# A change to a kernel

A Trainium2 kernel in raw Bass. Each change is traced through the code before it is run; then its result is given, and at the end why.

## The inputs

From the reference program:

~~~python
D_MODEL = 1024
BATCH = 1
SEQ = 256
DEPTH = 2
F32 = jnp.float32
EPS = 1e-6
MEM_LEN = 256
MAX_POS_OFFSET = 1024
SSM_WIDTH = 512
SSM_GROUP = 16
SSM_GROUPS = SSM_WIDTH // SSM_GROUP
SSM_STATE = 64
DT_MIN = 1e-3
DT_MAX = 1e-1
ATT_HEAD_DIM = 64
ATT_SLOTS = 4
DIL_PAIRS = ((128, 1), (512, 4), (2048, 16))
N_DIL = len(DIL_PAIRS)
ATT_HEADS = ATT_SLOTS * N_DIL
ATT_WIDTH = ATT_HEADS * ATT_HEAD_DIM
ATT_OUT = ATT_SLOTS * ATT_HEAD_DIM
BLOCK = 128
ROPE_THETA = 10000.0
X_HEADS = 4
X_HEAD_DIM = 128
X_WIDTH = X_HEADS * X_HEAD_DIM
N_BRANCH = 3
IN_COLS = SSM_WIDTH + 3 * ATT_WIDTH + X_WIDTH + N_BRANCH * D_MODEL
D_FF = 2816
N_EXPERTS = 8
TOP_K = 2
D_FF_EXPERT = 3584
N_DENSE = (DEPTH + 1) // 2
N_MOE = DEPTH // 2
kernel_name = 'hybrid_s5_dilated_memory_moe_block'
~~~

The reference program's inputs, by name, type and shape:

~~~text
x: float32 [1, 256, 1024]
mem: float32 [1, 256, 1024]
positions: int32 [1, 256]
norm_mix: float32 [2, 1024]
w_in: float32 [2, 1024, 6400]
ssm_a_re: float32 [2, 32, 64]
ssm_a_im: float32 [2, 32, 64]
ssm_log_dt: float32 [2, 32]
ssm_b_re: float32 [2, 32, 64, 16]
ssm_b_im: float32 [2, 32, 64, 16]
ssm_c_re: float32 [2, 32, 16, 64]
ssm_c_im: float32 [2, 32, 16, 64]
ssm_d: float32 [2, 512]
ssm_w_glu: float32 [2, 512, 1024]
w_ssm_out: float32 [2, 512, 1024]
att_q_norm: float32 [2, 64]
att_k_norm: float32 [2, 64]
w_att_out: float32 [2, 256, 1024]
norm_mem: float32 [2, 1024]
w_mem_kv: float32 [2, 1024, 1024]
mem_q_norm: float32 [2, 128]
mem_k_norm: float32 [2, 128]
w_mem_out: float32 [2, 512, 1024]
w_o: float32 [2, 1024, 1024]
norm_ffn: float32 [2, 1024]
ffn_w_gate: float32 [1, 1024, 2816]
ffn_w_up: float32 [1, 1024, 2816]
ffn_w_down: float32 [1, 2816, 1024]
moe_w_router: float32 [1, 1024, 8]
moe_w_gate: float32 [1, 8, 1024, 3584]
moe_w_up: float32 [1, 8, 1024, 3584]
moe_w_down: float32 [1, 8, 3584, 1024]
~~~

## The kernel

This version passes the check below. Parts that the changes do not touch are left out, as marked.

~~~python
import math
from contextlib import ExitStack
import numpy as np
import concourse.bass as bass
from concourse import mybir
F32 = mybir.dt.float32
F32R = mybir.dt.float32r
I32 = mybir.dt.int32
ALU = mybir.AluOpType
ACT = mybir.ActivationFunctionType
AX = mybir.AxisListType
P = 128
BANK = 512
# ... lines 14 to 21 left out
def decoder_trunk(nc, x_in, mem_in, positions, norm_mix, w_in, a_re, a_im, log_dt, b_re, b_im,
# ... lines 23 to 25 left out
    _, SEQ, D = x_in.shape
    MEM = mem_in.shape[1]
    L = norm_mix.shape[0]
    C = SEQ // P
    KD = D // P
# ... lines 31 to 41 left out
    SPAN = 128
# ... lines 43 to 50 left out
    NE = router.shape[2]
# ... lines 52 to 54 left out
    KT = TILE // BANK
# ... lines 56 to 58 left out
    KV_TILES, IN_FULL = 4, COLS // BANK
    MIX_TILES = KV_TILES + 2 * IN_FULL + 1 + 2 + 2 + 1 + 2 + 4
    NF = FF // 256
    FFN_TILES = 3 * NF
# ... lines 63 to 68 left out
    def sem(name):
        if name not in sems:
            sems[name] = ctx.enter_context(nc.semaphore(name))
        return sems[name]
    def buffers(stack):
        return lambda name, shape, dt=F32: stack.enter_context(nc.sbuf_tensor(name, shape, dt))
    with ctx:
        sb = buffers(ctx)
        ps = ctx.enter_context(nc.psum_tensor("ps", [P, 8, BANK], F32))
# ... lines 78 to 83 left out
        h_hi = renamed("h_hi", [P, C, D], F32R)
# ... lines 85 to 90 left out
        with ExitStack() as idle_ring:
            aT_last = buffers(idle_ring)("aT_last", [P, 2, BANK], F32R)
            h_lo = buffers(idle_ring)("h_lo", [P, C, D], F32R)
            xe = buffers(idle_ring)("xe", [P, KD, 2 * P])
# ... lines 95 to 97 left out
        ones = sb("ones", [P, P])
        before = sb("before", [P, P])
        ramp_i = sb("ramp_i", [P, SEQ], I32)
        ramp = sb("ramp", [P, SEQ])
# ... lines 102 to 104 left out
        gains = par[:, 0:3 * L * KD].rearrange("p (i l k) -> p i l k", i=3, l=L)
        dsk = par[:, 3 * L * KD:3 * L * KD + L * KS].rearrange("p (l q) -> p l q", l=L)
        gmq = par[:, NPAR - 2 * L:NPAR].rearrange("p (g l) -> p l g", g=2)
        ss = sb("ss", [P, 4])
        rs = sb("rs", [P, 4])
# ... lines 110 to 182 left out
        ffn = ExitStack()
        fb = buffers(ffn)
        hi = fb("hi", [P, H, TILE], F32R)
        lo = fb("lo", [P, H, TILE], F32R)
        aT_hi = fb("aT_hi", [P, BANK], F32R)
        aT_lo = fb("aT_lo", [P, BANK], F32R)
        gate_act = fb("gate_act", [P, BANK])
        act_out = fb("act_out", [P, BANK])
        dense_only = ExitStack()
# ... lines 192 to 198 stand in the diff
        y_lo = fb("y_lo", [P, D], F32R)
        disp_plain = renamed("disp_plain", [P, C, 2, P], F32)
        disp = fb("disp", [P, C, 2, P], F32R)
        dispT = fb("dispT", [P, C * P], F32R)
# ... lines 203 to 209 stand in the diff
        most = fb("most", [P, 1], I32)
        ffn.close()
        TURNS = MOE_TILES // RM
        def expert_tile(p):
            return ring_e[:, p % RM, :] if p % RM < RM - 1 else hT[:].rearrange("p k t -> p (k t)")
# ... lines 215 to 217 left out
        def spread(a, axis, n):
            a = a.unsqueeze(axis)
            shape = list(a.shape)
            shape[axis] = n
            return a.to_broadcast(shape)
# ... lines 223 to 278 left out
        COL_TILES = 2 + IN_FULL + 1 + 2 + 1 + 3 * 2 + 2
# ... lines 280 to 303 left out
            return sem(name), count + l * {"columns_done": COL_TILES}.get(name, MIDDLE)
# ... lines 305 to 323 left out
        def batches_to(l, name):
            n = KD // 2 + l * sum(b for _, b in BATCHES)
            for key, b in BATCHES:
                n += 0 if l > 0 and key in ("ssm", "b", "b2", "c") else b
                if key == name:
                    return n
# ... lines 330 to 360 left out
                        sp.wait_ge(sem(name), count + (0 if n < BASE[1] + R else {"columns_done": COL_TILES}.get(name, MIDDLE)))
# ... lines 362 to 439 left out
            sp.wait_ge(sem("routed"), 1)
# ... lines 441 to 449 left out
        def _(pool):
            built = sem("pool_chain")
            n = [0]
            def chain(ins):
                n[0] += 1
                ins.then_inc(built, 1)
                pool.wait_ge(built, n[0])
# ... lines 457 to 524 left out
            for c in range(C):
                chain(nc.gpsimd.memset(gmask(c, 0), 0.0))
                chain(nc.gpsimd.affine_select(out=gmask(c, 0), in_=gmask(c, 0), compare_op=ALU.is_ge, fill=NEG,
                                              base=SPAN - c * P, pattern=[[1, (c + 1) * P]], channel_multiplier=-1))
            pool.wait_ge(sem("grid_ready"), 1)
            for c in range(C):
                for g in range(NG):
                    last = nc.gpsimd.affine_select(out=gmask(c, g), in_=gmask(c, g), compare_op=ALU.is_ge, fill=NEG,
                                                   base=c * P, pattern=[[-1, (c + 1) * P]], channel_multiplier=1)
# ... lines 534 to 544 left out
            rsqrt_mean(rs[:, 0:C], ss[:, 0:C], D, (sem("mem_squared"), 1), sem("mem_rs"))
            for l in range(L):
                if l == 0:
                    second_input(0)
                rsqrt_mean(rs[:, 2:2 + C], ss[:, 2:2 + C], D, (sem("x_squared"), 2 * l + 1), sem("x_rs"))
# ... lines 550 to 552 left out
                for v in range(NV):
                    if l == 0 and v == 1:
                        pool.wait_ge(sem("rope_ready"), 1)
                        pool.wait_ge(params, 16 * 2 * L)
# ... lines 557 to 560 left out
                    if v == 3 and l == 0:
                        pool.wait_ge(sem("qk_squared"), 1)
                        chain(nc.gpsimd.tensor_scalar(flat(rqk), flat(rqk), 1.0 / HD, EPS, ALU.mult, ALU.add))
                        for heads, done in ((slice(0, HEADS), "q_rs"), (slice(HEADS, 2 * HEADS), "qk_rs")):
                            nc.gpsimd.tensor_tensor(rqk2[:, :, heads], rqk[:, :, heads],
                                                    half_neg[:, 0:C * HEADS].rearrange("p (c h) -> p c h", c=C),
                                                    ALU.pow).then_inc(sem(done), 1)
# ... lines 568 to 570 left out
                        continue
                    w = wv[v % 2]
                    pool.wait_ge(sem("states_turned"), NV * l + v + 1)
                    nc.gpsimd.tensor_tensor(w[:, :, 0, :], wc[:, :, 0, :], wp[:, :, 1, :], ALU.subtract)
                    nc.gpsimd.tensor_tensor(w[:, :, 1, :], wc[:, :, 1, :], wp[:, :, 0, :], ALU.add).then_inc(
# ... lines 576 to 581 stand in the diff
                    ssm_zeros(1)
                    second_input(1)
                    second_output(1)
                    rotary_gains(1)
        @block.tensor
        def _(pe):
# ... lines 588 to 615 left out
            def part(n, i, tiles, lhs, k_tile, width=BANK, between=None):
                pair = 2 * (acc[0] % 2)
                if acc[0] >= 2 and i == 0:
                    pe.wait_ge(sem("columns_used"), acc[0] - 1)
                w_hi, w_lo = split_weights(n + i, width, 1)
                for c in range(C):
# ... lines 622 to 628 left out
                                             first, end)
                    if c == 0 and between is not None:
                        between()
                if i < tiles - 1:
                    last.then_inc(sem("middle_tiles_used"), 1)
# ... lines 634 to 640 stand in the diff
                w_hi, w_lo = split_weights(n + 2 * i + half)
                for c in range(C):
                    for k in range(KT):
# ... lines 644 to 649 stand in the diff
            def block_pairs(src, k0, k1, wait):
                for k in range(k0, k1, 2):
                    batch([src[:, c, (k + i) * P:(k + i + 1) * P] for i in range(2) for c in range(C)], wait)
            def mixer(l):
                n = BASE[l]
# ... lines 655 to 672 left out
                block_pairs(x, 0, KD, (sem("x_loaded"), 16) if l == 0 else (sem("x_ready"), 1))
# ... lines 674 to 678 left out
                pe.wait_ge(sem("transposed_used"), batches_to(l, "h"))
# ... lines 680 to 693 left out
                    pe.wait_ge(sem("columns_used"), acc[0])
# ... lines 695 to 712 left out
                def rotated_input(v):
# ... lines 714 to 719 left out
                    for r in range(2):
                        col = SEQ + r * HALF
                        for late in range(2):
                            for s, j in enumerate(visit_groups(v)):
                                o = 32 * s
                                u = step_of(uT[o:o + 32, j // 4, :], "p (k m) -> p m k")
                                if late:
                                    last = nc.tensor.matmul(ps[:, 4 + s, col + 1:col + HALF], bT2[o:o + 32, j // 4, r, :],
                                                            u[:, 1, 0:HALF - 1], start=False, stop=True,
                                                            skip_group_check=True)
# ... lines 730 to 733 left out
                def direct_output(v):
                    if v < NV - 1:
                        pe.wait_ge(sem("bu_used"), NV * l + v + 2)
                    nc.tensor.matmul(step_of(ps[:, 6 + v % 2, 0:SEQ], "p (k m) -> p m k")[:, 1, :], mT[:, v, :],
                                     step_of(uT[:, v, :], "p (k m) -> p m k")[:, 1, :], start=True, stop=False,
                                     skip_group_check=True)
# ... lines 740 to 779 left out
                    head_blocks(z, MQ0, XH, (sem("columns_used"), all_columns))
# ... lines 781 to 827 left out
                        pe.wait_ge(sem("columns_used"), acc[0] - 1)
# ... lines 829 to 838 left out
                        last.then_inc(sem("columns_done"), 1)
# ... lines 840 to 862 left out
                            pe.wait_ge(sem("columns_used"), acc[0] - 1)
# ... lines 864 to 870 left out
                            last.then_inc(sem("columns_done"), 1)
                            narrow = narrow_rows(0)
                        elif t == "out":
                            pe.wait_ge(sem("columns_used"), COL_TILES * l + SOUT_COL)
# ... lines 875 to 885 left out
                pe.wait_ge(sem("transposed_used"), batches_to(l, "att_out"))
                w_hi, w_lo = split_weights(n + 2, D)
                for half in range(2):
                    pair = 2 * (acc[0] % 2)
                    pe.wait_ge(sem("columns_used"), acc[0] - 1)
# ... lines 891 to 897 left out
                    last.then_inc(sem("columns_done"), 1)
                pe.wait_ge(sem("transposed_used"), batches_to(l, "mem_out"))
                part(n + 3, 0, 1, omT, KS)
                part(n + 4, 0, 1, omT, KS, between=lambda: block_pairs(merged, 0, KT, (sem("merged_ready"), 2 * l + 1)))
                n += 5
                pe.wait_ge(sem("transposed_used"), batches_to(l, "mem_out") + 2)
                out_half_part(n, 0, 0)
                block_pairs(merged, KT, KD, (sem("merged_ready"), 2 * l + 2))
# ... lines 906 to 912 stand in the diff
                return (hi[:, m % H, :].rearrange("p (k n) -> p k n", n=width),
                        lo[:, m % H, :].rearrange("p (k n) -> p k n", n=width))
            def dense():
                def hidden(m, half, shift=0, between=None, bank=0):
# ... lines 917 to 952 left out
                hidden(0, 0, between=lambda: block_pairs(x, KT, KD, (sem("x_mixed"), 1)))
# ... lines 954 to 983 left out
                step(NF - 1, 3 * (NF - 2), NF)
                down(NF, FFN_TILES - 1, 0, False, True, lhs=(end_hi, end_lo))
            def experts():
                def keep_busy(count):
# ... lines 988 to 1017 stand in the diff
                            for c in range(C):
                                last = nc.tensor.matmul(o, part_[:, c, k * P:(k + 1) * P],
                                                        disp[:, c].rearrange("p i s -> p (i s)"),
                                                        start=i == 0 and c == 0, stop=i == 1 and c == C - 1,
                                                        skip_group_check=True)
                    last.then_inc(sem("gathered"), 1)
                def hidden(bank, m, shift, expert_=None):
                    for i in range(2):
                        if expert_ is not None:
                            pe.wait_ge(sem("xe_ready"), 2 * expert_ + 1 + i)
# ... lines 1028 to 1061 left out
                def expert(pair, odd, last_one):
# ... lines 1063 to 1072 left out
                    def step(f, shift, first, between=None, gathers=None):
# ... lines 1074 to 1076 left out
                        if gathers == 1:
                            pe.wait_ge(sem("xe_scaled"), 2 * pair + 3)
# ... lines 1079 to 1092 left out
                    for c, half in ADD_BY_HALVES if last_one else ADD_BY_ROWS:
                        if (c, half) == (0, 0) and last_one:
                            pe.wait_ge(sem("y_half_ready"), e // NE + 1)
                        elif c == 0 and half == (1 if last_one else 0):
                            pe.wait_ge(sem("y_ready"), e + 1)
                        t = slice(c * P, (c + 1) * P)
                        o = ps[:, ADD_BANKS[2 * c + half], :]
                        d = slice(half * BANK, (half + 1) * BANK)
                        nc.tensor.matmul(o, dispT[:, t], y_hi[:, d], start=True, stop=False)
                        nc.tensor.matmul(o, dispT[:, t], y_lo[:, d], start=False, stop=True).then_inc(
# ... lines 1103 to 1121 stand in the diff
                    else:
                        gather(pair0, 0)
                        gather(pair0, 1, 4)
                    gate_first(2 * pair0)
                    if pair0 == 0:
                        for p in range(NE // 2 - 1):
                            expert(p, 0, False)
                            expert(p, 1, False)
                    else:
                        with pe.Fori(0, NE // 2 - 1) as p:
                            expert(p + pair0, 0, False)
                            expert(p + pair0, 1, False)
                    expert(NE // 2 - 1 + pair0, 0, False)
                    expert(NE // 2 - 1 + pair0, 1, True)
                one_pass(0)
                pe.wait_ge(sem("routed"), 1)
# ... lines 1138 to 1146 left out
        def _(act):
            emptied = [0]
            cols = [0]
# ... lines 1150 to 1175 left out
                act.wait_ge(sem("columns_done"), cols[0] + 1)
# ... lines 1177 to 1188 left out
                last.then_inc(sem("columns_used"), 1)
            def sum_squares(slot, src, done, junk=h):
                for c in range(C):
                    last = nc.scalar.activation(junk[:, c, 0:D], src[:, c, :], ACT.Square,
                                                accum_out=ss[:, slot + c:slot + c + 1])
                last.then_inc(sem(done), 1)
# ... lines 1195 to 1216 left out
            def mixer(l):
                if l > 0:
                    act.wait_ge(sem("x_ready"), l)
                if l == 0:
# ... lines 1221 to 1223 left out
                    for q in range(0, KD, 2):
# ... lines 1225 to 1228 left out
                        for i in range(2):
                            last = nc.scalar.activation(xT_hi[:, q + i, :], b[:, i * SEQ:(i + 1) * SEQ], ACT.Copy,
                                                        scale=gains[:, 1, 0, q + i:q + i + 1])
# ... lines 1232 to 1244 left out
                def input_transposed():
                    for q in range(0, KD, 2):
                        act.wait_ge(sem("transposed"), emptied[0] + 1)
                        b = ps[:, 4 + emptied[0] % 4, :]
                        for i in range(2):
                            last = nc.scalar.activation(in_hi[:, q + i, :], b[:, i * SEQ:(i + 1) * SEQ], ACT.Copy,
                                                        scale=gains[:, 0, l, q + i:q + i + 1])
# ... lines 1252 to 1255 left out
                    act.wait_ge(sem("columns_done"), cols[0] + 1)
# ... lines 1257 to 1260 left out
                    last.then_inc(sem("columns_used"), 1)
# ... lines 1262 to 1347 left out
                        act.wait_ge(sem("columns_used"), cols[0])
# ... lines 1349 to 1401 left out
                for s in range(UNITS + 2):
# ... lines 1403 to 1413 left out
                    elif s < UNITS:
                        c, hd = (s - ATT_UNITS) // 2, (s - ATT_UNITS) % 2 * 2
                        act.wait_ge(sem("max_ready"), UNITS * l + s + 1)
                        for i in range(2):
                            last = nc.scalar.activation(
                                pr[:, s % 2, i * MEM:(i + 1) * MEM], ps[:, 4, i * MEM:(i + 1) * MEM], ACT.Exp,
                                scale=scale_mq[:, c, hd + i:hd + i + 1], bias=rm[:, 0, c, hd + i:hd + i + 1],
                                accum_out=rm[:, 1, c, hd + i:hd + i + 1])
# ... lines 1422 to 1428 left out
                                act.wait_ge(sem("columns_done"), cols[0] + 1)
                                act.wait_ge(sem("columns_used"), cols[0])
                                pair = 2 * (cols[0] % 2)
                                nc.scalar.activation(sig, ps[:, pair:pair + 2, :], ACT.Sigmoid).then_inc(
                                    sem("columns_used"), 1)
                            cols[0] += 1
                        elif t == "transposes":
                            act.wait_ge(sem("columns_done"), cols[0] + 1)
# ... lines 1437 to 1441 left out
                            act.wait_ge(sem("columns_used"), cols[0])
# ... lines 1443 to 1451 left out
                act.wait_ge(sem("columns_used"), COL_TILES * l + FIRST_OUT)
# ... lines 1453 to 1483 left out
            def dense():
                def split(m, shift, after=True, pair=None):
                    n = MIX_TILES + m
                    up = None if pair is None else (up_full[n % R], 16 * pair)
                    hi_part(ring[:, n % R, :], (full[n % R], 16 * (n // R + 1 + shift)), m, 3 * shift, after, up)
                for half in range(2):
                    act.wait_ge(sem("columns_done"), COL_TILES - 1 + half)
                    split(half, 0, False, 1)
                    for q in range(half * KT, (half + 1) * KT, 2):
                        act.wait_ge(sem("transposed"), emptied[0] + 1)
                        b = ps[:, 4 + emptied[0] % 4, :]
                        for i in range(2):
                            last = nc.scalar.activation(hT_hi[:, q + i, :], b[:, i * SEQ:(i + 1) * SEQ], ACT.Copy,
                                                        scale=gains[:, 2, 0, q + i:q + i + 1])
                        last.then_inc(sem("hT_hi_ready"), 1)
                        emptied[0] += 1
                act.wait_ge(sem("x_mixed"), 1)
                load_rates(nc.scalar, 1)
                sum_squares(2, x, "x_squared")
                def silu(gate_done, bank=0):
                    act.wait_ge(sem("split_used"), gate_done)
                    for c in range(C):
                        o = slice(c * 256, (c + 1) * 256)
                        last = nc.scalar.activation(gate_act[:, o], ps[:, bank + c, 0:256], ACT.Silu,
                                                    scale=rs[:, 2 + c:3 + c])
# ... lines 1509 to 1556 left out
                split(FFN_TILES - 1, 0)
                act_hi(NF, end_hi)
                for i in range(2):
                    act.wait_ge(sem("split_used"), FFN_TILES - 2 + i)
                    weights_high(1)
            def experts():
# ... lines 1563 to 1586 stand in the diff
                    nc.scalar.activation(xe_hi[:, k], xe[:, k, odd * P:(odd + 1) * P], ACT.Copy).then_inc(
                        sem("xe_hi_ready"), 1)
                def expert(pair, odd, last_one):
                    e = 2 * pair + odd
                    a0 = NF + NFE * e
                    s0 = MOE_TILES * e
                    M = FFN_TILES
# ... lines 1594 to 1597 left out
                    def act_hi(a, down_done, dst=aT_hi):
                        act.wait_ge(sem("actT_done"), a)
                        act.wait_ge(sem("split_used"), down_done)
                        nc.scalar.activation(dst[:, 0:BANK], ps[:, 2, :], ACT.Copy).then_inc(sem("aT_hi_ready"), 1)
# ... lines 1602 to 1623 left out
                    if last_one:
                        rest = slice(BANK, D)
                        act.wait_ge(sem("y_half_done"), e // NE + 1)
                        nc.scalar.activation(y_hi[:, 0:BANK], ps[:, 4, :], ACT.Copy).then_inc(sem("y_half_hi_ready"), 1)
                    act.wait_ge(sem("split_used"), M + s0 + MOE_TILES)
                    nc.scalar.activation(y_hi[:, rest], flat_banks(4, 2)[:, rest], ACT.Copy).then_inc(
                        sem("y_hi_ready"), 1)
                    if not last_one:
                        split(2, e + 1)
                def one_pass(pair0):
                    base = 2 * pair0
# ... lines 1635 to 1642 stand in the diff
                    expert(NE // 2 - 1 + pair0, 0, False)
                    expert(NE // 2 - 1 + pair0, 1, True)
                one_pass(0)
                act.wait_ge(sem("routed"), 1)
                busiest = act.value_load(most[0:1, 0:1])
                with act.If(busiest > P):
                    one_pass(NE // 2)
# ... lines 1650 to 1654 left out
        def _(dve):
            done = sem("vector_chain")
            n = [0]
            V = nc.vector
            def chain(ins):
                n[0] += 1
                ins.then_inc(done, 1)
                dve.wait_ge(done, n[0])
# ... lines 1663 to 1892 left out
                    dve.wait_ge(sem("columns_used"), COL_TILES * l + 2 + (3, 4)[i])
# ... lines 1894 to 1927 left out
            def attention(l):
# ... lines 1929 to 1941 left out
                for s in range(UNITS + 2):
# ... lines 1943 to 1977 left out
                        dve.wait_ge(sem("columns_used"), COL_TILES * l + VALUE_COL - 1)
                        dve.wait_ge(sem("columns_done"), COL_TILES * l + VALUE_COL)
                        pair = 2 * ((VALUE_COL - 1) % 2)
                        V.tensor_tensor(sout, ps[:, pair:pair + 2, :], sig, ALU.mult).then_inc(sem("columns_used"), 1)
                        dve.wait_ge(sem("columns_used"), COL_TILES * l + VALUE_COL)
                        V.memset(stat[:, 0, 3:4], 0.0).then_inc(sem("glu_done"), 1)
                    if s >= 1 and FILL[s - 1][0] == "transposes":
                        dve.wait_ge(sem("soT_hi_ready"), l + 1)
                        pair = 2 * ((SOUT_COL - 1) % 2)
                        V.tensor_tensor(flat(soT_lo), ps[:, pair:pair + 2, :].rearrange("p b n -> p (b n)"),
                                        flat(soT_hi).bitcast(F32), ALU.subtract).then_inc(sem("columns_used"), 1)
            cols = [0]
            def gate_of(b, half):
                return z[:, :, GATE0 + b * D + half * BANK:GATE0 + b * D + (half + 1) * BANK]
            def gated(b, half):
                dve.wait_ge(sem("columns_done"), cols[0] + 1)
# ... lines 1994 to 1996 left out
                V.tensor_tensor(dst, ps[:, pair:pair + 2, :], g, ALU.mult).then_inc(sem("columns_used"), 1)
                cols[0] += 1
            def add_branch(b, half):
                o = slice(half * BANK, (half + 1) * BANK)
                dve.wait_ge(sem("columns_used"), cols[0])
# ... lines 2002 to 2006 left out
            def residual(l, half):
                dve.wait_ge(sem("columns_done"), cols[0] + 1)
                pair = 2 * (cols[0] % 2)
                o = slice(half * BANK, (half + 1) * BANK)
                cols[0] += 1
                V.tensor_tensor(x[:, :, o], ps[:, pair:pair + 2, :], x[:, :, o], ALU.add).then_inc(
# ... lines 2013 to 2018 stand in the diff
                operand_low(oT, 0, 2, batches_to(l, "mem_qk"))
                dve.wait_ge(sem("ssm_gate_ready"), l + 1)
                gated(0, 0)
                operand_low(omT, 0, XH, batches_to(l, "att_out"))
# ... lines 2023 to 2042 left out
            def lo_part(src, m, shift):
                dve.wait_ge(sem("hi_ready"), m + 1 + shift)
                last = V.tensor_tensor(lo[:, m % H, :], src, hi[:, m % H, :].bitcast(F32), ALU.subtract)
                last.then_inc(sem("lo_ready"), 1)
# ... lines 2047 to 2054 left out
            def dense():
                def split(m, shift):
                    n_ = MIX_TILES + m
                    lo_part(ring[:, n_ % R, :], m, 3 * shift)
# ... lines 2059 to 2116 left out
                weights_low(1, 2)
                dve.wait_ge(sem("split_used"), FFN_TILES)
                for c in range(C):
                    last = V.tensor_tensor(x[:, c, :], ps[:, 4 + 2 * c:6 + 2 * c, :].rearrange("p b n -> p (b n)"),
                                           x[:, c, :], ALU.add)
# ... lines 2122 to 2135 stand in the diff
                other = spread(lg[:], 2, NE)
                for c in range(C):
                    V.tensor_tensor(cmp_[:, 1, c], other[:, c], mine[:, c], ALU.is_equal)
                for c in range(C):
                    last = V.tensor_tensor(cmp_[:, 0, c], other[:, c], mine[:, c], ALU.is_gt)
# ... lines 2141 to 2172 stand in the diff
            def experts():
                route()
# ... lines 2175 to 2188 stand in the diff
                    V.tensor_tensor(xe_lo[:, k], xe[:, k, odd * P:(odd + 1) * P], xe_hi[:, k].bitcast(F32),
                                    ALU.subtract).then_inc(sem("xe_ready"), 1)
                def split(p, e):
                    lo_part(expert_tile(p), FFN_TILES + p, MOE_TILES * e)
                def add_rows(e_here, e, order=ADD_BY_ROWS):
                    dve.wait_ge(sem("added"), 4 * e + 1)
                    for i, (c, half) in enumerate(order):
                        o = slice(half * BANK, (half + 1) * BANK)
                        dve.wait_ge(sem("combined"), 4 * e + i + 1)
                        V.scalar_tensor_tensor(x[:, c, o], ps[:, ADD_BANKS[2 * c + half], :],
                                               gate[:, c, bass.ds(e_here, 1)], x[:, c, o], ALU.mult,
                                               ALU.add).then_inc(sem("added"), 1)
                def expert(e_here, pair, odd, first_one, last_one):
# ... lines 2202 to 2214 left out
                    if ahead_:
                        dve.wait_ge(sem("gathered"), 2 * pair + 2)
# ... lines 2217 to 2238 left out
                    if last_one:
                        rest = slice(BANK, D)
                        dve.wait_ge(sem("y_half_hi_ready"), e // NE + 1)
                        V.tensor_tensor(y_lo[:, 0:BANK], y[:, 0:BANK], y_hi[:, 0:BANK].bitcast(F32),
                                        ALU.subtract).then_inc(sem("y_half_ready"), 1)
                    dve.wait_ge(sem("y_hi_ready"), e + 1)
                    V.tensor_tensor(y_lo[:, rest], y[:, rest], y_hi[:, rest].bitcast(F32),
                                    ALU.subtract).then_inc(sem("y_ready"), 1)
# ... lines 2247 to 2249 left out
                        split(2, e + 1)
                def one_pass(pair0):
                    base = 2 * pair0
                    dispatch(0)
# ... lines 2254 to 2267 stand in the diff
                        expert(2 * p, p + pair0, 0, False, False)
# ... lines 2269 to 2276 stand in the diff
                    V.tensor_scalar(slot_of[:], slot_of[:], float(P), None, ALU.subtract).then_inc(sem("slots_moved"), 1)
                    dve.wait_ge(sem("slots_moved"), 1)
                    one_pass(NE // 2)
                    V.memset(rstat[:, 0:1], 0.0).then_inc(sem("x_final"), 1)
# ... lines 2281 to 2311 left out
~~~

## The check

Each version is built for the chip and then run in the instruction-level simulator with its race detector on. The run must end, and the outputs must be finite and agree with the reference within bounds. A version can fail by a data race, a semaphore race, a deadlock, NaN or inf, wrong values, a read of memory that it has not written, or a refusal by the build. The simulator fills memory that was never written with NaN and refuses most reads of bytes that still belong to an earlier tile. The race detector takes semaphore waits and drains, with what follows from them, as order. Queue order serves between TensorE's matmuls and transposes, except in the row-tile case below; on another engine it does not order a compute instruction's write after an earlier compute instruction's read, whatever the distance. It also counts as data races, when nothing orders them, two engines on one PSUM bank and 32-partition quadrant, reads included; two matmuls from different row tiles of one tiling mode into one bank and quadrant; and two Pool instructions in which different Q7 cores both read or both write the same 16 partitions, the cores being counted from each operand's start partition. A wait on an engine's compute instruction covers its earlier compute instructions. Most reads of SBUF or PSUM bytes last written under another tensor's name are refused, padding included.

## Change 1, to the kernel above

~~~diff
--- before.py
+++ after.py
@@ -192,7 +192,10 @@
         hT_hi = buffers(dense_only)("hT_hi", [P, KD, SEQ], F32R)
         hT_lo = buffers(dense_only)("hT_lo", [P, KD, SEQ], F32R)
         dense_only.close()
-        fb("idle", [P, KD, P])
+        before_r = fb("before_r", [P, P], F32R)
+        ones_r = fb("ones_r", [P, P], F32R)
+        slot_ramp = fb("slot_ramp", [P, P])
+        fb("idle", [P, KD - 3, P])
         xe_hi = fb("xe_hi", [P, KD, P], F32R)
         xe_lo = fb("xe_lo", [P, KD, P], F32R)
         y_hi = fb("y_hi", [P, D], F32R)
@@ -203,7 +206,8 @@
         lg = fb("lg", [P, C, NE])
         cmp_ = fb("cmp", [P, 2, C, NE, NE])
         tie = fb("tie", [P, NE, NE])
-        sel = fb("sel", [P, C, NE])
+        sel = fb("sel", [P, C, NE], F32R)
+        rank = fb("rank", [P, C, NE])
         gate = fb("gate", [P, C, NE])
         slot_of = fb("slot_of", [P, C, NE + 1])
         rstat = fb("rstat", [P, 8])
@@ -576,6 +580,9 @@
                         sem("states_ready"), 1)
                 rsqrt_mean(flat(scale_mq), rm[:, 0].rearrange("p c h -> p (c h)"), 1, (sem("mq_squared"), l + 1),
                            sem("mq_rs"), XD * EPS)
+                if l == L - 1:
+                    pool.wait_ge(sem("x_squared"), 2 * L)
+                    chain(nc.gpsimd.tensor_tensor(ss[:, 2:2 + C], ss[:, 2:2 + C], ss[:, 0:C], ALU.add))
                 rsqrt_mean(rs[:, 2:2 + C], ss[:, 2:2 + C], D, (sem("x_squared"), 2 * l + 2), sem("x_rs"))
                 if l == 0:
                     load_matrices(nc.gpsimd, 1)
@@ -634,7 +641,7 @@
                 else:
                     acc[0] += 1
                     last.then_inc(sem("columns_done"), 1)
-            def out_half_part(n, i, half, between=None):
+            def out_half_part(n, i, half, between=None, rows_done=None):
                 if i == 0:
                     pe.wait_ge(sem("columns_used"), acc[0] + half - 1)
                 pair = 2 * ((acc[0] + half) % 2)
@@ -644,6 +651,8 @@
                         kk, t = i * KT + k, slice(c * P, (c + 1) * P)
                         last = split_product(ps[:, pair + c, :], xT_hi[:, kk, t], xT_lo[:, kk, t], w_hi[:, k, :],
                                              w_lo[:, k, :], kk == 0, kk == KD - 1)
+                    if c == 0 and rows_done is not None:
+                        last.then_inc(rows_done, 1)
                     if c == 0 and between is not None:
                         between()
                 last.then_inc(sem("middle_tiles_used" if i == 0 else "columns_done"), 1)
@@ -906,7 +915,8 @@
                 out_half_part(n, 0, 1)
                 pe.wait_ge(sem("transposed_used"), batches_to(l, "merged"))
                 out_half_part(n, 1, 0)
-                out_half_part(n, 1, 1, between=lambda: block_pairs(x, 0, KT, (sem("x_half_ready"), l + 1)))
+                out_half_part(n, 1, 1, between=lambda: block_pairs(x, 0, KT, (sem("x_half_ready"), l + 1)),
+                              rows_done=sem("first_rows_mixed") if l > 0 else None)
                 acc[0] += 2
             def split_tile(m, width, shift=0):
                 pe.wait_ge(sem("lo_ready"), m + 1 + shift)
@@ -988,30 +998,35 @@
                     for _ in range(count):
                         nc.tensor.matmul(ps[:, 2, 0:P], ident[:], ident[:], start=True, stop=True)
                 pe.wait_ge(sem("router_loaded"), 16)
-                for half in range(2):
-                    if half == 1:
-                        block_pairs(x, KT, KD, (sem("x_mixed"), 2))
-                        keep_busy(4)
-                    pe.wait_ge(sem("transposed_used"), batches_to(1, "ffn") - 2 + 2 * half)
-                    if half == 0:
-                        pe.wait_ge(sem("columns_used"), COL_TILES * L - 1)
+                def logits(k0, k1):
                     for c in range(C):
-                        for k in range(half * KT, (half + 1) * KT):
+                        for k in range(k0, k1):
                             last = nc.tensor.matmul(ps[:, LOGIT_BANKS[c], 0:NE], hT[:, k, c * P:(c + 1) * P],
                                                     rt[:, k, :], start=k == 0, stop=k == KD - 1, skip_group_check=True)
+                    return last
+                pe.wait_ge(sem("transposed_used"), batches_to(1, "ffn") - 2)
+                pe.wait_ge(sem("columns_used"), COL_TILES * L - 1)
+                logits(0, KT)
+                for q in range(2):
+                    block_pairs(x, KT + 2 * q, KT + 2 * q + 2, (sem("x_last_parts"), q + 1))
+                for q in range(2):
+                    pe.wait_ge(sem("transposed_used"), batches_to(1, "ffn") - 1 + q)
+                    last = logits(KT + 2 * q, KT + 2 * q + 2)
                 last.then_inc(sem("logits_done"), 1)
-                keep_busy(8)
+                keep_busy(4)
+                pe.wait_ge(sem("places_operands_ready"), 1)
                 pe.wait_ge(sem("selected"), 1)
-                nc.tensor.matmul(ps[:, 3, 0:NE], before[:], sel[:, 0, :], start=True, stop=True)
-                nc.tensor.matmul(ps[:, 3, NE:2 * NE], before[:], sel[:, 1, :], start=True, stop=False)
-                nc.tensor.matmul(ps[:, 3, NE:2 * NE], ones[:], sel[:, 0, :], start=False, stop=True)
-                nc.tensor.matmul(ps[:, 3, 2 * NE:3 * NE], ones[:], sel[:, 0, :], start=True, stop=False)
-                nc.tensor.matmul(ps[:, 3, 2 * NE:3 * NE], ones[:], sel[:, 1, :], start=False,
+                nc.tensor.matmul(ps[:, 3, 0:NE], before_r[:], sel[:, 0, :], start=True, stop=True)
+                nc.tensor.matmul(ps[:, 3, NE:2 * NE], before_r[:], sel[:, 1, :], start=True, stop=False)
+                nc.tensor.matmul(ps[:, 3, NE:2 * NE], ones_r[:], sel[:, 0, :], start=False,
                                  stop=True).then_inc(sem("places_done"), 1)
-                keep_busy(6)
+                nc.tensor.matmul(ps[:, 3, 2 * NE:3 * NE], ones_r[:], sel[:, 0, :], start=True, stop=False)
+                nc.tensor.matmul(ps[:, 3, 2 * NE:3 * NE], ones_r[:], sel[:, 1, :], start=False,
+                                 stop=True).then_inc(sem("totals_done"), 1)
+                keep_busy(4)
                 def gather(pair, half, bank=6):
                     pe.wait_ge(sem("dispatch_ready"), pair + 1)
-                    pe.wait_ge(sem("h_ready"), 1)
+                    pe.wait_ge(sem("h_ready"), C)
                     for k in range(half * KT, (half + 1) * KT):
                         o = ps[:, bank + k % KT // 2, k % 2 * 2 * P:(k % 2 + 1) * 2 * P]
                         for i, part_ in enumerate((h_hi, h_lo)):
@@ -1103,19 +1118,19 @@
                             sem("combined"), 1)
                 def first_gather():
                     pe.wait_ge(sem("dispatch_ready"), 1)
-                    pe.wait_ge(sem("h_hi_ready"), 1)
-                    for i, part_ in enumerate((h_hi, h_lo)):
-                        if i == 1:
-                            pe.wait_ge(sem("h_ready"), 1)
-                        for k in range(KD):
-                            o = ps[:, 6 - k // KT * 2 + k % KT // 2, k % 2 * 2 * P:(k % 2 + 1) * 2 * P]
+                    pe.wait_ge(sem("h_hi_ready"), C)
+                    for half in range(2):
+                        for i, part_ in enumerate((h_hi, h_lo)):
                             for c in range(C):
-                                last = nc.tensor.matmul(o, part_[:, c, k * P:(k + 1) * P],
-                                                        disp[:, c].rearrange("p i s -> p (i s)"),
-                                                        start=i == 0 and c == 0 and k % 2 == 0,
-                                                        stop=i == 1 and c == C - 1, skip_group_check=True)
-                            if i == 1 and k % KT == KT - 1:
-                                last.then_inc(sem("gathered"), 1)
+                                if i == 1 and half == 0:
+                                    pe.wait_ge(sem("h_ready"), c + 1)
+                                for k in range(half * KT, (half + 1) * KT):
+                                    o = ps[:, 6 - 2 * half + k % KT // 2, k % 2 * 2 * P:(k % 2 + 1) * 2 * P]
+                                    last = nc.tensor.matmul(o, part_[:, c, k * P:(k + 1) * P],
+                                                            disp[:, c].rearrange("p i s -> p (i s)"),
+                                                            start=i == 0 and c == 0 and k % 2 == 0,
+                                                            stop=i == 1 and c == C - 1, skip_group_check=True)
+                        last.then_inc(sem("gathered"), 1)
                 def one_pass(pair0):
                     if pair0 == 0:
                         first_gather()
@@ -1563,24 +1578,41 @@
                 def split(p, e):
                     hi_part(expert_tile(p), (full_e[p % RM], 16 * (TURNS * e + p // RM + 1)), FFN_TILES + p,
                             MOE_TILES * e)
+                nc.scalar.activation(before_r[:], before[:], ACT.Copy)
+                nc.scalar.activation(ones_r[:], ones[:], ACT.Copy).then_inc(sem("places_operands_ready"), 1)
+                act.wait_ge(sem("columns_done"), COL_TILES * L - 1)
+                split(0, 0)
+                def half_squares(half, done):
+                    o = slice(half * BANK, (half + 1) * BANK)
+                    for c in range(C):
+                        last = nc.scalar.activation(h[:, c, o], x[:, c, o], ACT.Square,
+                                                    accum_out=ss[:, 2 * half + c:2 * half + c + 1])
+                    last.then_inc(sem(done), 1)
                 for q in range(0, KT, 2):
                     from_batch(pairs(hT, q, lambda k: gains[:, 2, 1, k:k + 1]))
-                act.wait_ge(sem("columns_done"), COL_TILES * L)
-                split(0, 0)
+                act.wait_ge(sem("x_half_ready"), L)
+                half_squares(0, "x_half_squared")
                 for q in range(KT, KD, 2):
                     from_batch(pairs(hT, q, lambda k: gains[:, 2, 1, k:k + 1]))
-                act.wait_ge(sem("x_mixed"), L)
-                sum_squares(2, x, "x_squared")
-                split(1, 0)
+                act.wait_ge(sem("x_last_parts"), 2)
+                half_squares(1, "x_squared")
                 act.wait_ge(sem("x_rs"), 2 * L)
                 for c in range(C):
-                    last = nc.scalar.activation(h_hi[:, c, :], x[:, c, :], ACT.Copy, scale=rs[:, 2 + c:3 + c])
-                last.then_inc(sem("h_hi_ready"), 1)
+                    nc.scalar.activation(h_hi[:, c, :], x[:, c, :], ACT.Copy, scale=rs[:, 2 + c:3 + c]).then_inc(
+                        sem("h_hi_ready"), 1)
+                act.wait_ge(sem("columns_done"), COL_TILES * L)
+                split(1, 0)
                 act.wait_ge(sem("logits_ready"), 1)
                 for c in range(C):
                     last = nc.scalar.activation(lg[:, c, :], lg[:, c, :], ACT.Exp, scale=rs[:, 2 + c:3 + c])
                 last.then_inc(sem("routes_exp"), 1)
-                split(2, 0)
+                def first_high(half):
+                    act.wait_ge(sem("gathered"), half + 1)
+                    for k in range(half * KT, (half + 1) * KT):
+                        o = k % 2 * 2 * P
+                        nc.scalar.activation(xe_hi[:, k], ps[:, 6 - 2 * half + k % KT // 2, o:o + P], ACT.Copy,
+                                             scale=gains[:, 2, 1, k:k + 1]).then_inc(
+                                                 sem("xe_hi_ready" if k % KT == KT - 1 else "first_xe_hi_ready"), 1)
                 def gathered_high(pair, odd, half):
                     k = slice(half * KT, (half + 1) * KT)
                     act.wait_ge(sem("xe_scaled"), 2 * pair + 1 + half)
@@ -1635,8 +1667,12 @@
                     if base:
                         for i in range(3):
                             split(i, base)
-                    for half in range(2):
-                        gathered_high(pair0, 0, half)
+                        for half in range(2):
+                            gathered_high(pair0, 0, half)
+                    else:
+                        first_high(0)
+                        split(2, 0)
+                        first_high(1)
                     for p in range(NE // 2 - 1):
                         expert(p + pair0, 0, False)
                         expert(p + pair0, 1, False)
@@ -2013,6 +2049,15 @@
                     sem("columns_used"), 1)
                 dve.wait_ge(sem("columns_used"), cols[0])
                 V.memset(mark[:], 0.0).then_inc(sem("x_mixed" if half else "x_half_ready"), 1)
+            def last_residual():
+                pair = 2 * (cols[0] % 2)
+                dve.wait_ge(sem("first_rows_mixed"), 1)
+                V.tensor_tensor(x[:, 0, BANK:D], ps[:, pair, :], x[:, 0, BANK:D], ALU.add)
+                dve.wait_ge(sem("columns_done"), cols[0] + 1)
+                for q in range(2):
+                    o = slice(q * BANK // 2, (q + 1) * BANK // 2)
+                    xo = x[:, 1, BANK:D][:, o]
+                    V.tensor_tensor(xo, ps[:, pair + 1, o], xo, ALU.add).then_inc(sem("x_last_parts"), 1)
             def merge(l):
                 cols[0] = COL_TILES * l + FIRST_OUT
                 weights_low(l)
@@ -2122,14 +2167,14 @@
                 last.then_inc(sem("x_ready"), 1)
                 dve.wait_ge(sem("x_ready"), 1)
             def route():
-                for c in range(1):
-                    V.memset(slot_of[:], -1.0)
+                V.memset(slot_of[:], 0.0)
+                V.tensor_scalar(slot_ramp[:], ramp[:, 0:P], 1.0, None, ALU.add)
                 V.memset(tie[:], 0.0)
                 chain(V.memset(rstat[:], 0.0))
                 for e in range(1, NE):
                     last = V.memset(tie[:, e, 0:e], 1.0)
-                residual(1, 1)
                 lo_part(expert_tile(0), FFN_TILES, 0)
+                last_residual()
                 dve.wait_ge(sem("logits_done"), 1)
                 chain(V.tensor_copy(lg[:], ps[:, LOGIT_BANKS[0]:LOGIT_BANKS[0] + C, 0:NE]))
                 mine = spread(lg[:], 3, NE)
@@ -2141,32 +2186,31 @@
                 chain(last)
                 chain(V.tensor_tensor(cmp_[:, 1], cmp_[:, 1], spread(tie[:], 1, C), ALU.mult))
                 chain(V.tensor_tensor(cmp_[:, 0], cmp_[:, 0], cmp_[:, 1], ALU.add))
-                chain(V.tensor_reduce(sel[:], cmp_[:, 0], AX.X, ALU.add))
-                last = V.tensor_scalar(sel[:], sel[:], 2.0, None, ALU.is_lt)
-                last.then_inc(sem("selected"), 1)
+                chain(V.tensor_reduce(rank[:], cmp_[:, 0], AX.X, ALU.add))
+                V.tensor_scalar(sel[:], rank[:], 2.0, None, ALU.is_lt).then_inc(sem("selected"), 1)
                 dve.wait_ge(sem("selected"), 1)
                 chain(V.tensor_reduce(rstat[:, 0:2], lg[:], AX.X, ALU.max))
                 V.tensor_tensor(lg[:], lg[:], spread(rstat[:, 0:2], 2, NE), ALU.subtract).then_inc(
                     sem("logits_ready"), 1)
+                normed_rows_low(0)
                 dve.wait_ge(sem("places_done"), 1)
-                where = slot_of[:, :, 0:NE]
-                chain(V.tensor_scalar(where, ps[:, 3, 0:C * NE].rearrange("p (c e) -> p c e", c=C), 1.0, None, ALU.add))
-                chain(V.tensor_tensor(where, where, sel[:], ALU.mult))
-                chain(V.tensor_scalar(where, where, 1.0, None, ALU.subtract))
+                chain(V.scalar_tensor_tensor(out=slot_of[:, :, 0:NE],
+                                             in0=ps[:, 3, 0:C * NE].rearrange("p (c e) -> p c e", c=C), scalar=1.0,
+                                             in1=sel[:].bitcast(F32), op0=ALU.add, op1=ALU.mult))
+            def busiest_expert():
+                dve.wait_ge(sem("totals_done"), 1)
                 chain(V.tensor_reduce(rstat[:, 4:5], ps[:, 3, 2 * NE:3 * NE], AX.X, ALU.max))
-                last = V.tensor_copy(most[:], rstat[:, 4:5])
-                last.then_inc(sem("routed"), 1)
+                V.tensor_copy(most[:], rstat[:, 4:5]).then_inc(sem("routed"), 1)
                 V.memset(rstat[:, 5:6], 0.0).then_inc(sem("added"), 1)
-            def normed_rows_low():
+            def normed_rows_low(c):
                 dve.wait_ge(sem("x_rs"), 2 * L)
-                dve.wait_ge(sem("h_hi_ready"), 1)
-                for c in range(C):
-                    last = V.scalar_tensor_tensor(out=h_lo[:, c, :], in0=x[:, c, :], scalar=rs[:, 2 + c:3 + c],
-                                                  in1=h_hi[:, c, :].bitcast(F32), op0=ALU.mult, op1=ALU.subtract)
-                last.then_inc(sem("h_ready"), 1)
+                dve.wait_ge(sem("h_hi_ready"), c + 1)
+                V.scalar_tensor_tensor(out=h_lo[:, c, :], in0=x[:, c, :], scalar=rs[:, 2 + c:3 + c],
+                                       in1=h_hi[:, c, :].bitcast(F32), op0=ALU.mult, op1=ALU.subtract).then_inc(
+                                           sem("h_ready"), 1)
             def route_weights():
                 dve.wait_ge(sem("routes_exp"), 1)
-                chain(V.tensor_tensor(gate[:], lg[:], sel[:], ALU.mult))
+                chain(V.tensor_tensor(gate[:], lg[:], sel[:].bitcast(F32), ALU.mult))
                 chain(V.tensor_reduce(rstat[:, 2:4], gate[:], AX.X, ALU.add))
                 chain(V.reciprocal(rstat[:, 2:4], rstat[:, 2:4]))
                 chain(V.tensor_tensor(gate[:], gate[:], spread(rstat[:, 2:4], 2, NE), ALU.mult))
@@ -2175,14 +2219,30 @@
                 def dispatch(e):
                     for i in range(2):
                         for c in range(C):
-                            last = V.tensor_scalar(disp[:, c, i, :], ramp[:, 0:P], slot_of[:, c, bass.ds(e + i, 1)], None,
-                                                   ALU.is_equal)
+                            last = V.tensor_scalar(disp[:, c, i, :], slot_ramp[:], slot_of[:, c, bass.ds(e + i, 1)],
+                                                   None, ALU.is_equal)
                     last.then_inc(sem("dispatch_ready"), 1)
                 def scale_gathered(pair, half, bank=6):
                     k = slice(half * KT, (half + 1) * KT)
                     dve.wait_ge(sem("gathered"), 2 * pair + 1 + half)
                     V.tensor_tensor(xe[:, k], ps[:, bank:bank + 2, :].rearrange("p b (k t) -> p (b k) t", t=2 * P),
                                     spread(gains[:, 2, 1, k], 2, 2 * P), ALU.mult).then_inc(sem("xe_scaled"), 1)
+                def first_low(half):
+                    for k in range(half * KT, (half + 1) * KT):
+                        if k % KT == KT - 1:
+                            dve.wait_ge(sem("xe_hi_ready"), half + 1)
+                        else:
+                            dve.wait_ge(sem("first_xe_hi_ready"), (KT - 1) * half + k % KT + 1)
+                        o = k % 2 * 2 * P
+                        last = V.scalar_tensor_tensor(out=xe_lo[:, k], in0=ps[:, 6 - 2 * half + k % KT // 2, o:o + P],
+                                                      scalar=gains[:, 2, 1, k:k + 1], in1=xe_hi[:, k].bitcast(F32),
+                                                      op0=ALU.mult, op1=ALU.subtract)
+                    last.then_inc(sem("xe_ready"), 1)
+                def first_odd(half):
+                    k = slice(half * KT, (half + 1) * KT)
+                    b = ps[:, 6 - 2 * half:8 - 2 * half, :].rearrange("p b (k t) -> p (b k) t", t=2 * P)
+                    V.tensor_tensor(xe[:, k, P:2 * P], b[:, :, P:2 * P], spread(gains[:, 2, 1, k], 2, P),
+                                    ALU.mult).then_inc(sem("xe_scaled"), 1)
                 def gathered_low(e, odd, half):
                     k = slice(half * KT, (half + 1) * KT)
                     dve.wait_ge(sem("xe_hi_ready"), 2 * e + 1 + half)
@@ -2254,14 +2314,19 @@
                     if base:
                         for i in range(3):
                             split(i, base)
+                        for half in range(2):
+                            scale_gathered(pair0, half, 6 - 2 * half)
+                            gathered_low(base, 0, half)
                     else:
-                        normed_rows_low()
+                        normed_rows_low(1)
+                        split(1, 0)
+                        first_low(0)
+                        first_low(1)
+                        split(2, 0)
+                        for half in range(2):
+                            first_odd(half)
+                        busiest_expert()
                         route_weights()
-                    for half in range(2):
-                        scale_gathered(pair0, half, 6 - 2 * half)
-                        gathered_low(base, 0, half)
-                        if not base:
-                            lo_part(expert_tile(1 + half), FFN_TILES + 1 + half, 0)
                     expert(0, pair0, 0, True, False)
                     expert(1, pair0, 1, False, False)
                     with dve.Fori(1, NE // 2 - 1) as p:
@@ -2269,8 +2334,8 @@
                         expert(2 * p + 1, p + pair0, 1, False, False)
                     expert(NE - 2, NE // 2 - 1 + pair0, 0, False, False)
                     expert(NE - 1, NE // 2 - 1 + pair0, 1, False, True)
+                one_pass(0)
                 dve.wait_ge(sem("routed"), 1)
-                one_pass(0)
                 busiest = dve.value_load(most[0:1, 0:1])
                 with dve.If(busiest > P):
                     dve.wait_ge(sem("stored"), 16 * 2)
~~~

### Trace

1. The hunks in order:
 - Allocation: `before_r`, `ones_r` and `slot_ramp` (512 bytes each per partition) come out of `idle`. `sel` becomes F32R and `rank` is added.
 - Pool: adds `ss[:,0:2]` into `ss[:,2:4]` for the last layer.
 - `out_half_part`: new increment `first_rows_mixed` after row block c = 0.
 - PE experts: logits in three pieces, bank 3 placement matmuls in F32R, split between `places_done` and `totals_done`. `gather` waits `h_ready` C.
 - `first_gather`: reordered by half, then part, then c.
 - ACT: operand copies, `half_squares`, per-row `h_hi_ready`, `first_high`.
 - DVE: `last_residual`, `rank`/`sel`, fused `slot_of`, `busiest_expert`, `normed_rows_low(c)`, `first_low`, `first_odd`. `one_pass(0)` moves before the `routed` wait.

2. Allocation. Four pieces, 3 × 128 + 5 × 128 elements, equal the old 8 × 128, so `xe_hi` does not move. `rank` adds 2 × 8 × 4 = 64 bytes. ACT writes `before_r` and `ones_r`, DVE writes `slot_ramp`, and PE waits `places_operands_ready` 1 and `selected` 1 before reading them. Which mixer buffers lie under these bytes is in left-out lines; the printed lines show no conflict.

3. Sums of squares. Do the halves reach the pool complete? `half_squares(0)` fills `ss[:,0:2]` and `half_squares(1)` fills `ss[:,2:4]`, then raises `x_squared` to 4. The pool waits `2 * L` = 4, which covers both ACT halves, and `chain` waits for its add. That closes it.

4. Last residual. IN_COLS = 512 + 2304 + 512 + 3072 = 6400, so IN_FULL = 12 and COL_TILES = 2+12+1+2+1+6+2 = 26. At the last half `cols[0]` = 51, so `pair` = 2. PE fills bank 2 for c = 0, increments `first_rows_mixed`, transposes through `between`, then writes bank 3. DVE reads bank 2 after that increment, and bank 3 only after `columns_done` 52. Only layer 1 increments the new semaphore, once, so its value 1 is unambiguous.

5. Transposes of the last half. For q = 0, k = 4, 5 covers columns 512 to 767, and the first `x_last_parts` increment follows DVE's write of `x[:,1,512:768]`, and of `x[:,0,512:1024]` before it. For q = 1, k = 6, 7 waits for 2. `logits(4,6)` waits one batch short of the total and `logits(6,8)` waits the total. `keep_busy` writes bank 2 only after PE has waited on `x_last_parts`, past DVE's bank 2 read.

6. Could DVE block on `lo_part(expert_tile(0))` before `last_residual`? It needs ACT's `split(0, 0)`, which waits `columns_done` 51. PE gets there from the first output half without the last residual. No cycle shows in the printed waits; the loader's waits are left out.

7. Placement matmuls. PE issues:
 - matmul 1: bank 3, columns 0:8;
 - matmuls 2 and 3: bank 3, columns 8:16, the third with `.then_inc(sem("places_done"), 1)`;
 - matmuls 4 and 5: `ps[:, 3, 2 * NE:3 * NE]`, columns 16:24, the fifth with `totals_done`.
 No wait stands between matmul 3 and matmul 4. DVE does `dve.wait_ge(sem("places_done"), 1)` and then reads `ps[:, 3, 0:C * NE]`, columns 0:16 of the same bank, over all partitions.

8. Is that read ordered against matmuls 4 and 5 by something else? `places_done` covers matmuls 1 to 3 only. `normed_rows_low(0)` sits before that wait, and its waits are `x_rs` 4 and `h_hi_ready` 1, from the pool and ACT; neither follows from the totals matmuls. `totals_done` is waited on only in `busiest_expert`, much later. In the other direction PE waits for nothing from the DVE read before matmul 4. Disjoint columns do not help: the Trainium skill's PSUM page says a different address in the same bank and quadrant still collides. The old code placed its single `places_done` on the fifth matmul, so this overlap is new. The pair is unordered on every schedule: a data race on bank 3.

9. `first_gather`. Half 0 goes to banks 6, 7 and half 1 to banks 4, 5. At i = 0, c = 0, k = 0 starts the bank and k = 1 runs with start off onto cleared bits in other columns, so it overwrites. The sum then adds c = 1 and both `h_lo` parts. `h_ready` 1 and 2 match the two rows of `normed_rows_low`. The values stand.

10. `first_high` against `first_low`. Half 0, k = 0: ACT reads bank 6 columns 0:128 and increments `first_xe_hi_ready` to 1. ACT at k = 1 reads bank 6 columns 256:384 with no wait. DVE at k = 0 waits for 1 and reads bank 6 columns 0:128. Does anything separate DVE's k = 0 from ACT's k = 1? ACT waits only `gathered`, and DVE waits only for value 1. Two engines read one bank and quadrants unordered. Middle trip k = 2: DVE waits 3 and reads bank 7 while ACT's k = 3 reads bank 7 too. In half 1, k = 4 waits 3 + 0 + 1 = 4 and meets ACT's k = 5 in bank 4. The last trip k = 7 waits `xe_hi_ready` 2, past all ACT reads. The check counts read against read, so this is a second race of the same kind.

11. Remaining places. `slot_of` = (place + 1)·sel gives 0 for unselected rows, and `slot_ramp` runs 1 to 128, so they match no slot; the spare column stays 0 as well. In-place values and counts agree: `xe_ready` rises once per half, and `xe_scaled` rises to 2 through `first_odd`. Moving the `routed` wait after `one_pass(0)` still places it before `value_load`. In `first_low` the operands are one PSUM tensor, one SBUF tensor and a [P,1] scalar, which is legal for VectorE.

12. Weighing. No deadlock or arithmetic error appears in the printed lines. Two bank conflicts are unordered on every schedule: DVE's read of bank 3 against matmuls 4 and 5, met first, and the ACT and DVE reads of banks 4 to 7 in the first gathered halves. The forecast is that the race detector reports a PSUM bank conflict, most likely on bank 3.

Verdict before the run: it fails with a data race (chance of passing: 4 in 100).

### Result

The version failed with a data race.

~~~text
PsumBankConflict: PSUM bank conflict (core 0): DVE READ(ps) and the earlier PE WRITE(ps) both use PSUM bank 3, partitions 0-31, and nothing orders them: the earlier instruction is PE instruction #3742 and engine DVE is only synchronized with PE instructions through #3740.
Prior Instruction I-5531 :  PE Matmult out=[dt.float32@ps_set+1552:[[4096, 128], [1, 8]]] in=[dt.float32r@sel_set+8:[[16, 128], [1, 8]], dt.float32r@ones_r_set:[[128, 128], [1, 128]]] start_tensor_calc=False stop_tensor_calc=True tile_size=(128, 128) tile_position=(0, 0)  update:S[totals_done]++1
Current Instruction I-16980 : DVE TensorScalarPtr wait:S[places_done]>=1 out=[dt.float32@slot_of_set:[[18, 128], [9, 2], [1, 8]]] in=[dt.float32@ps_set+1536:[[4096, 128], [1, 16]], 1, dt.float32@sel_set:[[16, 128], [1, 16]]] op0=AluOpType.add reverse0=False op1=AluOpType.mult reverse1=False apply_transpose=False is_tensor_scalar_addr=False is_scalar_tensor_tensor=True is_tensor_tensor_scan=False negate_second_output=False  update:S[vector_chain]++1
~~~

## Trying a fix

Steps 7 and 8 found this: #3742 raises `totals_done`; DVE's `places_done` wait reaches only #3740. The bank 3 totals need DVE's read first, which `dispatch_ready` supplies without delaying dispatch. Step 10's ACT-DVE overlap needs waits per bank; `busiest_expert` moves ahead of likely bank 3 reuse.

~~~diff
--- before.py
+++ after.py
@@ -1021,7 +1021,4 @@
                 nc.tensor.matmul(ps[:, 3, NE:2 * NE], ones_r[:], sel[:, 0, :], start=False,
                                  stop=True).then_inc(sem("places_done"), 1)
-                nc.tensor.matmul(ps[:, 3, 2 * NE:3 * NE], ones_r[:], sel[:, 0, :], start=True, stop=False)
-                nc.tensor.matmul(ps[:, 3, 2 * NE:3 * NE], ones_r[:], sel[:, 1, :], start=False,
-                                 stop=True).then_inc(sem("totals_done"), 1)
                 keep_busy(4)
                 def gather(pair, half, bank=6):
@@ -1119,4 +1116,7 @@
                 def first_gather():
                     pe.wait_ge(sem("dispatch_ready"), 1)
+                    nc.tensor.matmul(ps[:, 3, 2 * NE:3 * NE], ones_r[:], sel[:, 0, :], start=True, stop=False)
+                    nc.tensor.matmul(ps[:, 3, 2 * NE:3 * NE], ones_r[:], sel[:, 1, :], start=False,
+                                     stop=True).then_inc(sem("totals_done"), 1)
                     pe.wait_ge(sem("h_hi_ready"), C)
                     for half in range(2):
@@ -2230,8 +2230,8 @@
                 def first_low(half):
                     for k in range(half * KT, (half + 1) * KT):
-                        if k % KT == KT - 1:
+                        if k % KT >= KT - 2:
                             dve.wait_ge(sem("xe_hi_ready"), half + 1)
                         else:
-                            dve.wait_ge(sem("first_xe_hi_ready"), (KT - 1) * half + k % KT + 1)
+                            dve.wait_ge(sem("first_xe_hi_ready"), (KT - 1) * half + k % KT // 2 * 2 + 2)
                         o = k % 2 * 2 * P
                         last = V.scalar_tensor_tensor(out=xe_lo[:, k], in0=ps[:, 6 - 2 * half + k % KT // 2, o:o + P],
@@ -2321,4 +2321,5 @@
                         normed_rows_low(1)
                         split(1, 0)
+                        busiest_expert()
                         first_low(0)
                         first_low(1)
@@ -2326,5 +2327,4 @@
                         for half in range(2):
                             first_odd(half)
-                        busiest_expert()
                         route_weights()
                     expert(0, pair0, 0, True, False)
~~~

`dispatch_ready` follows DVE's placement read, so both totals matmuls come after it. `first_low` waits for 2 and 5, or for `xe_hi_ready`, so ACT has left the bank. The totals read now precedes `xe_ready`, on which the expert matmuls wait. No cycle appears: `totals_done` needs only the dispatch already issued. The main risk is a left-out access to banks 4 to 7 before `first_odd`, whose reads follow `xe_ready`; that looks less likely than a pass. Chance of passing: 77 in 100.

The patched version passed the check.

The run confirms that the patched version has no reported race; it was not run on a chip. The patch cures the bank 3 fault by placing the totals after DVE's read. The totals did not need that order: a DVE wait for the fifth matmul before the read, as in the kernel before the change, would meet the rule too, but it would take back the early read. It gives up ACT and DVE overlap within a bank and the late place of `busiest_expert`. That move guesses at "likely bank 3 reuse" in left-out lines, and no run tested it or the `first_low` hunk alone.

## Why change 1 failed

The rule is the check's: two engines on one PSUM bank and quadrant need an order, whatever their columns. The Trainium skill's PSUM page counts reads against reads too. Before the change, `places_done` sat on the fifth matmul.

A chip would be exposed: that page gives `PSUM_COLLISION` and mostly wrong data for the reader when accesses coincide. Whether they coincide here is not run.

The trace in hindsight. The forecast was right, and by the reported cause. Steps 7 and 8 decided it.

Step 10 named a second race, between ACT and DVE reads in `first_high` and `first_low`. The run stopped before it, so no message confirms it. In the patched version DVE enters each bank only after both ACT reads of that bank.

Step 2 left the mixer buffers under the new names to unseen lines, and step 6 the loader's waits. The patched version passes with the same allocation and the same order of `lo_part` and `last_residual`, which settles both for the simulator. Step 2's "before reading them" is too wide: PE reads `before_r` and `ones_r`, while `slot_ramp` is read by DVE in `dispatch`.

To carry over. When one completion semaphore over a group of matmuls is split so that a reader may start earlier, check whether matmuls after the new increment still write the reader's PSUM bank and quadrant, whatever their columns, with nothing else to order them against the read. Do the same where ScalarE hands a bank to VectorE, or the reverse, one slice at a time, since unordered reads by both are a conflict as well.
